# A change to a kernel

A Trainium2 kernel in raw Bass for eight cores. Each change is traced through the code before it is run; then its result is given, and at the end why.

## The inputs

From the reference program:

~~~python
D_MODEL = 1024
BATCH = 1
SEQ = 1024
DEPTH = 1
N_META = 16
HEAD_DIM = 64
CONV_WIDTH = D_MODEL // 4
CONV_HEADS = CONV_WIDTH // HEAD_DIM
CONV_K = 3
POOL_WIDTH = D_MODEL // 4
POOL_WINDOWS = (2, 4, 8, 16)
N_POOL_GROUPS = len(POOL_WINDOWS)
PG = POOL_WIDTH // N_POOL_GROUPS
ATTN_WIDTH = D_MODEL // 2
ATTN_HEADS = ATTN_WIDTH // HEAD_DIM
MIX_WIDTH = CONV_WIDTH + POOL_WIDTH + ATTN_WIDTH
IN_WIDTH = 3 * CONV_WIDTH + POOL_WIDTH + 3 * ATTN_WIDTH
D_FF = 4 * D_MODEL
Q_BLOCK = 128
EPS = 1e-6
SPLITS = (CONV_WIDTH, 2 * CONV_WIDTH, 3 * CONV_WIDTH,
          3 * CONV_WIDTH + POOL_WIDTH,
          3 * CONV_WIDTH + POOL_WIDTH + ATTN_WIDTH,
          3 * CONV_WIDTH + POOL_WIDTH + 2 * ATTN_WIDTH)
kernel_name = "hybrid_conv_pool_stickbreak_trunk"
_drawn_inputs = setup_inputs
def setup_inputs(seed: int = 0) -> dict:
    key = jax.random.key(seed)
    ks = jax.random.split(key, 12)
    f32 = jnp.float32
    nrm = lambda k, s: jax.random.normal(k, s, f32)
    return {
        "x": nrm(ks[0], (BATCH, SEQ, D_MODEL)),
        "meta_tokens": nrm(ks[1], (N_META, D_MODEL)),
        "g_mix": 1.0 + 0.02 * nrm(ks[2], (DEPTH, D_MODEL)),
        "w_in": nrm(ks[3], (DEPTH, D_MODEL, IN_WIDTH)) * D_MODEL ** -0.5,
        "w_conv": nrm(ks[4], (DEPTH, CONV_K, CONV_WIDTH)) * CONV_K ** -0.5,
        "w_pool": nrm(ks[5], (DEPTH, N_POOL_GROUPS, PG, PG)) * PG ** -0.5,
        "pool_scale": 1.0 + 0.02 * nrm(ks[6], (DEPTH, POOL_WIDTH)),
        "w_out": nrm(ks[7], (DEPTH, MIX_WIDTH, D_MODEL)) * MIX_WIDTH ** -0.5,
        "g_mlp": 1.0 + 0.02 * nrm(ks[8], (DEPTH, D_MODEL)),
        "w_up": nrm(ks[9], (DEPTH, D_MODEL, D_FF)) * D_MODEL ** -0.5,
        "w_down": nrm(ks[10], (DEPTH, D_FF, D_MODEL)) * D_FF ** -0.5,
        "g_final": 1.0 + 0.02 * nrm(ks[11], (D_MODEL,)),
    }
def setup_inputs(seed=0):
    import zlib
    import numpy as np
    out = dict(_drawn_inputs(seed))
    spreads = {}
    factors = {'meta_tokens': 2.744,
     'g_mix': 2.988,
     'pool_scale': 31.506,
     'g_mlp': 13.403,
     'g_final': 7.973}
    for name, (base, spread) in spreads.items():
        noise = np.random.default_rng([zlib.crc32(name.encode()), seed]).standard_normal(out[name].shape)
        drawn = base * np.exp(spread * noise) if base else spread * noise
        out[name] = __import__('jax').numpy.asarray(drawn.astype(out[name].dtype))
    for name, factor in factors.items():
        out[name] = (out[name] * factor).astype(out[name].dtype)
    return out
~~~

## The kernel

This version passes the check below. Parts that the changes do not touch are left out, as marked.

~~~python
from contextlib import ExitStack
import concourse.bass as bass
from concourse import mybir
F32 = mybir.dt.float32
F32R = mybir.dt.float32r
BF16 = mybir.dt.bfloat16
ALU = mybir.AluOpType
AXIS = mybir.AxisListType
ACT = mybir.ActivationFunctionType
P = 128
BANK = 512
EPS = 1e-6
CORES = 8
D, SEQ, N_META, D_FF = 1024, 1024, 16, 4096
HD, CONV, POOL, ATTN = 64, 256, 256, 512
WINDOWS = (2, 4, 8, 16)
MASKED = -float(2 ** 40)
KT = D // P
LP = N_META + SEQ
NB = SEQ // P
OWN = P // NB
HALO = 2 * OWN
PAIRS = ATTN // P
PW = 2 * P
Z_BANKS = (2, 3, 4, 7)
Z_RING = len(Z_BANKS)
Y_BANK = 5
OUT_BANKS = (6, 1)
UP_BANKS = (0, 7, 2)
TURN_BANKS = (3, 4)
H_BANKS = (3, 2, 4, 5)
SUM_BANKS = (5, 6)
V_CHUNKS = 4
Q_AT = V_CHUNKS
POOL_AT = Q_AT + PAIRS
K_AT = POOL_AT + 2
CONV_UNITS = [("cc", 0), ("cx", 0), ("cb", 0), ("cc", 1), ("cx", 1), ("cb", 1)]
CONV_AT = K_AT + PAIRS
OUT_AT = CONV_AT + len(CONV_UNITS)
DEEP_AT = OUT_AT + 3
MLP_AT = OUT_AT + KT
FG = D_FF // BANK
MLP = [("up", f, j) for j0 in (0, 2) for f in (0, 1) for j in (j0, j0 + 1)] + [("up", 2, j) for j in range(4)]
# ... lines 44 to 46 left out
CHUNKS = MLP_AT + len(MLP)
CW = 1024
WHOLE_KEYS = 3
K_SPLIT = N_META + P * WHOLE_KEYS
Q_WHOLE = PW - 2 * OWN * WHOLE_KEYS
HEAD_X = 272
HEAD_G = BANK + HEAD_X
HEAD_W = HEAD_G + D // P
ROW_RING = 4
ROW_OWN, ROW_META, ROWS = NB, NB + 1, NB + 2
G_MIX, G_MLP, SCALE, TAPS, NVEC = 0, 8, 16, 18, 24
def chunk_of(kind, f, j):
    return MLP_AT + MLP.index((kind, f, j))
def trunk(nc, head_in, xt, x_rows, vecs, w_pool, g_final, w_all, out):
    cursor = [-(-nc.sbuf_base // 64) * 64]
    def region(size):
        start = cursor[0]
        cursor[0] += -(-size // 32) * 32
        return start
    def at(name, shape, dt, offset):
        return nc.alloc_sbuf_tensor_at(name, shape, dt, offset=offset)
    XT = region(2 * KT * LP * 4)
    VR = region((NB + 1) * ATTN * 4)
    KR = region(2 * PAIRS * LP * 4)
    QR = region(2 * PAIRS * PW * 4)
    AR = region(2 * V_CHUNKS * CW * 4)
    RB = region(LP * 4)
    KF = region(2 * K_SPLIT * 4)
    RING = region(3 * 2 * CW * 4)
    RAW = region(4 * CW * 4)
    HI_LO = 2 * CW * 4
    RING_B = 3
    RING_C = 7
    FEAT = XT + RING_C * HI_LO
    xt_hl = at("xt_hl", [P, 2, KT, LP], F32R, XT)
# ... lines 82 to 86 left out
    KHALF = 2 * LP * 4
    x_pack = at("x_pack", [P, 2, KT, P], F32R, KR + 2 * KHALF)
    META_LO = 32
    x_meta = at("x_meta", [P, KT, META_LO + N_META], F32R, KR)
    v_meta = at("v_meta", [P, ATTN], F32, KR + 2048)
    diag_hi = at("diag_hi", [P, LP], F32R, KR + 4096)
    diag_lo = at("diag_lo", [P, LP], F32R, KR + 4096 + LP * 4)
    k_hl = [at(f"k_hl{p}", [P, 2, K_SPLIT], F32R, KR + p * KHALF) for p in range(PAIRS)]
    k_tail = [at(f"k_tail{p}", [P, LP - K_SPLIT], F32, KR + p * KHALF + 2 * K_SPLIT * 4) for p in range(PAIRS)]
    Q_AT_END = KR + 3 * KHALF + 2 * K_SPLIT * 4 + (LP - K_SPLIT) * 4
    q_tail = at("q_tail", [P, PAIRS, Q_WHOLE], F32, Q_AT_END)
    q_hi = at("q_hi", [P, PAIRS, PW], F32R, QR)
    q_lo = at("q_lo", [P, PAIRS, PW], F32R, QR + PAIRS * PW * 4)
    r_row = at("r_row", [P, LP], F32, RB)
    x_tok = at("x_tok", [P, D], F32, RB)
    kf = at("kf", [P, 2, K_SPLIT], F32, KF)
    ones = at("ones", [P, P], F32, KF)
# ... lines 104 to 112 left out
    later = at("later", [P, 2, 2, PW], F32, o + 20480)
# ... lines 114 to 121 left out
    g_final_b = at("g_final_b", [P, D], F32, o + 24576)
    o_sum = at("o_sum", [P, D], F32, o + 28672)
    h = at("h", [P, D], F32, VR)
    junk = at("junk", [P, D], F32, VR + 4096)
    o_buf = at("o_buf", [P, D], F32, VR + 8192)
    o_gain = at("o_gain", [P, D], F32, VR + 12288)
    o = KR + 2 * KHALF + 2 * KT * P * 4
    un = at("un", [P, NB, HALO], F32, o)
    win_a = at("win_a", [P, NB, HALO], F32, o + 1024)
    win_b = at("win_b", [P, NB, HALO], F32, o + 2048)
    pooled = at("pooled", [P, 2, P], F32, o + 3072)
    o = KR + 3 * CW * 4
    cc = at("cc", [P, NB, OWN + 2], F32, o)
    prod = at("prod", [P, NB, OWN + 2], F32, o + 576)
    r_sq = at("r_sq", [P, NB, OWN + 2], F32, o + 1152)
    conv = at("conv", [P, NB, OWN], F32, o + 1728)
# ... lines 138 to 144 left out
    raw = [at(f"raw{i}", [P, CW], F32, RAW + i * 4096) for i in range(4)]
    raw += [at(f"raw{i}", [P, CW], F32, KR + (i - 4) * 4096) for i in range(4, 7)]
    raw += [at(f"raw{i}", [P, CW], F32, KR + 2 * KHALF + (i - 7) * 4096) for i in range(7, 11)]
    EXTRA = region(3 * CW * 4)
# ... lines 149 to 151 left out
    RING_DEEP = len(ring_deep)
    def const(name, shape, dt):
        n = 1
        for s in shape[1:]:
            n *= s
        return at(name, shape, dt, region(n * (2 if dt == BF16 else 4)))
# ... lines 158 to 163 left out
    mixed = const("mixed", [P, 4, P], F32)
# ... lines 165 to 170 left out
    H_SPLITS = range(MLP_AT, MLP_AT + 6)
    RAW_AT = DEEP_AT + 1
    RAW_RING = (11, 12, 13, 14, 0, 1, 2, 3)
    RAW_DEEP = (4, 5, 6, 11, 12, 13, 14, 0, 1, 2, 7, 8, 9, 10, 3)
    def raw_slot(n):
        if n < POOL_AT:
            return n % 4
        return RAW_RING[(n - POOL_AT) % len(RAW_RING)] if n < RAW_AT else RAW_DEEP[(n - RAW_AT) % len(RAW_DEEP)]
    def raw_before(n):
        return max((i for i in range(n) if raw_slot(i) == raw_slot(n)), default=None)
    def loaded(n):
        return 16 * sum(raw_slot(i) == raw_slot(n) for i in range(n + 1))
    def parts(n):
        if n < V_CHUNKS:
            return tuple(w[:, 2 * n:2 * n + 2, :].rearrange("p k n -> p (k n)") for w in (wv_hi, wv_lo))
        hi, lo = ring_b[n % RING_B] if n < DEEP_AT else ring_deep[(n - DEEP_AT) % RING_DEEP]
        return hi[:], lo[:]
    K_CUTS = [(0, K_SPLIT), (K_SPLIT, 320), (K_SPLIT + 320, 320)]
    ROW_CUTS = [(5, N_META, BANK), (6, N_META + BANK, BANK), (7, 0, N_META)]
    K_UNITS = [("k", p, c) for p in range(PAIRS) for c in range(3)]
    UNITS = [("pool", 0), ("pool", 1)] + K_UNITS[:2] + [("map", 0)] + K_UNITS[2:] + CONV_UNITS
    UNIT_ATTN = UNITS.index(("k", 2, 0))
    UNIT_CONV = UNITS.index(("cc", 0))
    X_PARTS = [(0, 0, HEAD_X), (0, HEAD_X, 256), (0, HEAD_X + 256, LP - HEAD_X - 256)] + [(k, 0, LP) for k in range(1, KT)]
    FIRST = sum(k == 0 for k, _, _ in X_PARTS)
    WARM_STEPS = 10
    def value_raw(k):
        return head[:, 0:ATTN] if k == 0 else raw[k // 2][:, (k % 2) * ATTN:(k % 2 + 1) * ATTN]
    def x_part(i):
        k, c0, w = X_PARTS[i]
        return head[:, ATTN:ATTN + w] if i == 0 else x_raw[:, k, c0:c0 + w]
    def x_gain(k):
        return head[:, HEAD_G + k:HEAD_G + k + 1]
    TILES = [(7, 6, 5), (4,), (3,), (2,), (1,), (0,), (-1,)]
    NT = len(TILES)
    SLOTS = 2 * NT
    WHOLE_FROM = NT
    def first(b):
        return max(b, 0)
    def width(b):
        return PW - 2 * OWN * first(b)
    def rows(b):
        return P if b >= 0 else N_META
    def keys(b):
        return slice(N_META + P * b, N_META + P * (b + 1)) if b >= 0 else slice(0, N_META)
    def offset(t, b):
        return sum(2 * width(i) for i in TILES[t % NT] if i > b)
    def cols(t):
        return sum(2 * width(i) for i in TILES[t % NT])
    def trows(t):
        return rows(TILES[t % NT][-1])
    def piece(view, t, b, a):
        o = offset(t, b) + a * width(b)
        return view[0:rows(b), o:o + width(b)]
    def both(view, t, b):
        o = offset(t, b)
        return view[0:rows(b), o:o + 2 * width(b)].rearrange("p (a n) -> p a n", a=2)
    STEPS = [(u, k) for u in range(UNIT_ATTN, len(UNITS)) for k in range(KT)]
    SHARES = {-1: 12, 0: 12, 1: 12, 2: 12, 3: 8, 4: 8, 5: 8, 6: 8, 7: 8, 8: 8}
    OUT_SLOTS = {0: 10, 1: 11, 2: 12, 3: 13}
    def steps_in(s):
        begin = sum(n for i, n in SHARES.items() if i < s)
        return STEPS[begin:begin + SHARES.get(s, 0)]
    def units_in(s):
        return [u for u, k in steps_in(s) if k == KT - 1]
    def out_in(s):
        return [k for k, i in OUT_SLOTS.items() if i == s]
    def chunk_unit(u):
        kind, i = UNITS[u][:2]
        return {"pool": POOL_AT, "k": K_AT}[kind] + i if kind in ("pool", "k") else CONV_AT + u - UNIT_CONV
    def halved(u):
        return UNITS[u][0] == "k" and UNITS[u][2] == 0
    def k_rank(u):
        return sum(halved(i) for i in range(u))
    def last_unit(n):
        return max(u for u in range(len(UNITS)) if UNITS[u][0] != "map" and chunk_unit(u) == n)
    def splits_after(u):
        return [n for n in range(POOL_AT + RING_B, DEEP_AT) if last_unit(n - RING_B) == u]
    EARLY_SPLITS = {11: (0, 1), 12: (2, 3), 13: (4,)}
    def splits_in(s):
        return ([n for u in units_in(s - 1) for n in splits_after(u)] + [DEEP_AT + i for i in EARLY_SPLITS.get(s, ())])
    SPLITS = list(range(Q_AT, POOL_AT + RING_B)) + [n for u in range(UNIT_ATTN) for n in splits_after(u)]
    SPLITS += [n for s in range(SLOTS) for n in splits_in(s)] + list(range(H_SPLITS[0], CHUNKS))
    assert sorted(SPLITS) == list(range(Q_AT, CHUNKS))
    def split_rank(n):
        return SPLITS.index(n) + 1
    def quarter(i):
        return slice((i % 2) * PW, (i % 2 + 1) * PW)
    AHEAD = 4
    LAST_TURN = chunk_of("up", FG - 1, 3) + AHEAD + 4
    UP_END = {chunk_of("up", f, 3): f for f in range(FG)}
    with ExitStack() as ctx:
        psum = ctx.enter_context(nc.psum_tensor("psum", [P, 8, BANK], F32))
        def sem(name):
            return ctx.enter_context(nc.semaphore(name))
# ... lines 266 to 268 left out
        head_loaded, wv_first_made, packed, zeros_made = sem("head_loaded"), sem("wv_first_made"), sem("packed"), sem("zeros_made")
        raw_loaded = [sem(f"raw_loaded{i}") for i in range(len(raw))]
        wv_hi_done, wv_lo_done = sem("wv_hi_done"), sem("wv_lo_done")
        consts_made, tri_made, dve_step, pool_step = sem("consts_made"), sem("tri_made"), sem("dve_step"), sem("pool_step")
        hi_done, lo_done, out_used, mlp_used = sem("hi_done"), sem("lo_done"), sem("out_used"), sem("mlp_used")
        x_hi_done, x_lo_done, sq_made, sq_zero = sem("x_hi_done"), sem("x_lo_done"), sem("sq_made"), sem("sq_zero")
        row_loaded = [sem(f"row_loaded{i}") for i in range(ROW_RING)]
        ms_ready, sd_ready, diag_made, row_ready, r_ready = (
            sem("ms_ready"), sem("sd_ready"), sem("diag_made"), sem("row_ready"), sem("r_ready"))
        r_tok_made, v_meta_made = sem("r_tok_made"), sem("v_meta_made")
        v_ready, v_saved = sem("v_ready"), sem("v_saved")
        q_part, q_saved, q_turned, q_hi_made, q_lo_made, q_tail_made = (
            sem("q_part"), sem("q_saved"), sem("q_turned"), sem("q_hi_made"), sem("q_lo_made"), sem("q_tail_made"))
        proj_ready, proj_free, k_hi_made, k_lo_made = sem("proj_ready"), sem("proj_free"), sem("k_hi_made"), sem("k_lo_made")
# ... lines 283 to 285 left out
        later_zero, later_added, sp_hi_made = sem("later_zero"), sem("later_added"), sem("sp_hi_made")
# ... lines 287 to 296 left out
        o_made = [sem("o_made0"), sem("o_made1")]
        def used(n):
            if n < POOL_AT:
                return q_part, n - Q_AT + 1
            if n < OUT_AT:
                return proj_ready, last_unit(n) + 1
            if n < MLP_AT - 2:
                return out_used, n - OUT_AT + 1
            if n < MLP_AT:
                return part_ready, 2
            kind, f, j = MLP[n - MLP_AT]
            if kind == "up" and j == 3:
                return up_ready, f + 1
            return mlp_used, sum(MLP[i][0] == "down" or MLP[i][2] < 3 for i in range(n - MLP_AT + 1))
        block = ctx.enter_context(nc.Block())
        @block.sync
        def _(sp_eng):
            def load_chunk(n):
                before = raw_before(n)
                if before is not None and before < V_CHUNKS:
                    sp_eng.wait_ge(wv_lo_done, 2 * before + 2)
                elif before is not None:
                    sp_eng.wait_ge(lo_done, split_rank(before))
                elif raw_slot(n) == 14:
                    sp_eng.wait_ge(v_ready, NB + 1)
                elif 4 <= raw_slot(n) < 11:
                    sp_eng.wait_ge(z_ready, NT if raw_slot(n) < 7 else SLOTS)
                sp_eng.dma_start(raw[raw_slot(n)][:], w_all[n]).then_inc(raw_loaded[raw_slot(n)], 16)
            def load_x(i):
                k, c0, w = X_PARTS[i]
                sp_eng.dma_start(x_raw[:, k, c0:c0 + w], xt[:, k, c0:c0 + w]).then_inc(x_loaded[i], 16)
            def load_row(i):
                if i >= ROW_RING:
                    sp_eng.wait_ge(sq_made, i - ROW_RING + 1)
                n = N_META if i == ROW_META else P
                sp_eng.dma_start(row[i % ROW_RING][0:n, :], x_rows[i, 0:n, :]).then_inc(row_loaded[i % ROW_RING], 16)
            sp_eng.dma_start(head[:], head_in).then_inc(head_loaded, 16)
            for i in range(1, FIRST):
                load_x(i)
            sp_eng.dma_start(raw[0][:, ATTN:CW], w_all[0, :, ATTN:CW]).then_inc(raw_loaded[0], 16)
            sp_eng.wait_ge(head_loaded, 16)
            load_x(FIRST)
            for j in range(1, V_CHUNKS):
                load_chunk(j)
                load_x(FIRST + 2 * j - 1)
                load_x(FIRST + 2 * j)
            sp_eng.dma_start(vec[:], vecs).then_inc(vec_loaded, 16)
            sp_eng.wait_ge(consts_made, 1)
            for g in range(len(WINDOWS)):
                r = (g % 2) * HD
# ... lines 347 to 360 left out
            for n in range(2):
                sp_eng.wait_ge(o_made[n], 1)
                sp_eng.dma_start(out[:, n * BANK:(n + 1) * BANK], o_buf[:, n * BANK:(n + 1) * BANK]).then_inc(stored, 16)
            sp_eng.wait_ge(stored, 32)
        @block.gpsimd
        def _(pool):
            steps = [0]
            def link(ins):
                steps[0] += 1
                ins.then_inc(pool_step, 1)
                pool.wait_ge(pool_step, steps[0])
            nc.gpsimd.memset(pool_w[:], 0.0).then_inc(consts_made, 1)
            link(nc.gpsimd.memset(ones[:], 1.0))
            for eye in (ident, ident_bf):
# ... lines 375 to 381 left out
            link(nc.gpsimd.memset(neg_f[:], -1.0))
            nc.gpsimd.affine_select(out=neg_f[:], in_=neg_f[:], compare_op=ALU.is_gt, fill=0.0, base=1,
                                    pattern=[[-1, P]], channel_multiplier=1).then_inc(consts_made, 1)
            pool.wait_ge(wv_lo_done, 1)
            for q in (q_hi, q_lo):
                nc.gpsimd.memset(q[:].bitcast(F32), 0.0).then_inc(consts_made, 1)
            pool.wait_ge(x_lo_done, len(X_PARTS))
            nc.gpsimd.memset(q_tail[:], 0.0).then_inc(consts_made, 1)
            def split_k(u):
                _, p, c = UNITS[u]
                c0, w = K_CUTS[c]
                pool.wait_ge(k_hi_made, k_rank(u) + 1)
                nc.gpsimd.tensor_tensor(k_hl[p][:, 1, c0:c0 + w], kf[:, k_rank(u) % 2, 0:w], k_hl[p][:, 0, c0:c0 + w].bitcast(F32),
                                        ALU.subtract).then_inc(k_lo_made, 1)
            pool.wait_ge(v_ready, NB + 1)
            nc.gpsimd.memset(later[:], 0.0).then_inc(later_zero, 1)
            for u in range(UNIT_ATTN):
                if halved(u):
                    split_k(u)
            for u in units_in(-1):
                if halved(u):
                    split_k(u)
            def add_later(t):
                g, n = t // NT, t % NT
                for i, b in enumerate(TILES[n]):
# ... lines 407 to 410 left out
                    if i == 0:
                        if t == NT:
                            pool.wait_ge(s_ready, NT)
                            nc.gpsimd.memset(later[:], 0.0).then_inc(later_zero, 1)
                        pool.wait_ge(later_zero, g + 1)
                        pool.wait_ge(sp_made, t + 1)
                        if n:
                            pool.wait_ge(later_added, g * (NT - 1) + n)
                            pool.wait_ge(s_ready, t)
                            pool.wait_ge(l_lo_made, min(t, NT) - 1)
                    else:
                        pool.wait_ge(pool_step, steps[0])
                    old = later[:, n % 2 if i == 0 else (n + 1) % 2, :, o:PW]
                    ins = nc.gpsimd.tensor_tensor(later[:, (n + 1) % 2, :, o:PW], old, src, ALU.add)
# ... lines 425 to 436 left out
        def _(act):
            def split_hi(n):
                act.wait_ge(raw_loaded[raw_slot(n)], loaded(n))
                if n >= DEEP_AT + RING_C:
                    act.wait_ge(*used(n - RING_DEEP))
                elif n >= DEEP_AT:
                    act.wait_ge(proj_ready, len(UNITS))
                elif n >= Q_AT + RING_B:
                    act.wait_ge(*used(n - RING_B))
                nc.scalar.activation(parts(n)[0], raw[raw_slot(n)][:], ACT.Copy).then_inc(hi_done, 1)
            def square(i):
                n = N_META if i == ROW_META else P
                col = 0 if i == ROW_META else i + 1
                act.wait_ge(row_loaded[i % ROW_RING], 16 * (i // ROW_RING + 1))
                act.wait_ge(sq_zero, 1)
                v = row[i % ROW_RING][0:n, :]
                nc.scalar.activation(v, v, ACT.Square, accum_out=r_tok[0:n, col:col + 1]).then_inc(sq_made, 1)
            nc.scalar.preload_act_table_set("sqrt_and_others")
            for k in range(KT):
                if k == 1 or k and k % 2 == 0:
                    act.wait_ge(raw_loaded[raw_slot(k // 2)], loaded(k // 2))
                if k >= 1:
                    nc.scalar.activation(wv_hi[:, k, :], value_raw(k), ACT.Copy).then_inc(wv_hi_done, 1)
                for i, (kk, c0, w) in enumerate(X_PARTS):
                    if kk != k:
                        continue
                    act.wait_ge(head_loaded if i == 0 else x_loaded[i], 16)
                    nc.scalar.activation(xt_hl[:, 0, k, c0:c0 + w], x_part(i), ACT.Copy, scale=x_gain(k)).then_inc(x_hi_done, 1)
            for i in range(ROW_RING):
                square(i)
# ... lines 467 to 476 left out
            def save_v(b, n):
                act.wait_ge(v_ready, n + 1)
                nc.scalar.activation(v_all[:, b + 1, :], psum[:, b, :], ACT.Copy, scale=r_tok[:, b + 1:b + 2]).then_inc(v_saved, 1)
# ... lines 480 to 492 left out
            def k_high(u):
                _, p, c = UNITS[u]
                c0, w = K_CUTS[c]
                act.wait_ge(proj_free, u + 1)
                nc.scalar.activation(k_hl[p][:, 0, c0:c0 + w], kf[:, k_rank(u) % 2, 0:w], ACT.Copy).then_inc(k_hi_made, 1)
            def queries_hi():
                act.wait_ge(q_turned, 1)
                act.wait_ge(consts_made, 11)
                for j in range(2):
                    r = slice(HD * j, HD * (j + 1))
                    nc.scalar.activation(q_tail[r, :, :].rearrange("p a (b t) -> p a b t", t=2 * OWN)[..., j * OWN:(j + 1) * OWN],
                                         psum[r, 4, :].rearrange("p (a b t) -> p a b t", a=PAIRS, b=NB)[:, :, WHOLE_KEYS:, :],
                                         ACT.Copy, scale=HD ** -0.5).then_inc(q_tail_made, 1)
                    nc.scalar.activation(q_hi[r, :, :].rearrange("p a (b t) -> p (a b) t", b=NB)[:, :, j * OWN:(j + 1) * OWN],
                                         psum[r, 4, :].rearrange("p (b t) -> p b t", t=OWN), ACT.Copy,
                                         scale=HD ** -0.5).then_inc(q_hi_made, 1)
# ... lines 509 to 534 left out
            def weights(t):
                act.wait_ge(s_ready, t + 1)
                if t >= 2:
                    act.wait_ge(a_used, t - 1)
                r, w = trows(t), cols(t)
                src, dst = psum[0:r, Z_BANKS[t % Z_RING], 0:w], a_buf[0:r, t % 2, 0:w]
                nc.scalar.activation(dst, src, ACT.Exp).then_inc(a_made, 1)
            def features_hi(g):
                act.wait_ge(a_used, NT * (g + 1))
                if g == 0:
                    act.wait_ge(z_ready, NT)
                else:
                    act.wait_ge(proj_ready, len(UNITS))
                for j in range(2):
                    r = slice(HD * j, HD * (j + 1))
                    dst = feat_attn[g][r, 0].rearrange("p a (b t) -> p (a b) t", b=NB)
                    src = psum[r, Y_BANK, :].rearrange("p (b t) -> p b t", t=2 * OWN)[:, :, j * OWN:(j + 1) * OWN]
                    nc.scalar.activation(dst, src, ACT.Copy).then_inc(y_hi_made, 1)
# ... lines 553 to 566 left out
            def turned_hi(i):
                act.wait_ge(hf_made, i + 1)
                nc.scalar.activation(ht_hi[:, 2 * i:2 * i + 2, :].rearrange("p k t -> p (k t)"), hf[:, i // 2, quarter(i)],
                                     ACT.Copy).then_inc(ht_hi_made, 1)
            def mt_high(f):
                act.wait_ge(m_turned, f + 1)
                if f >= 2:
                    act.wait_ge(*used(chunk_of("down", f - 2, 3)))
                nc.scalar.activation(mt_hi[:, f % 2, :], psum[:, TURN_BANKS[f % 2], :], ACT.Copy).then_inc(mt_hi_made, 1)
# ... lines 576 to 613 left out
        def _(dve):
            steps = [0]
            def link(ins):
                steps[0] += 1
                ins.then_inc(dve_step, 1)
                dve.wait_ge(dve_step, steps[0])
            def split_lo(n):
                hi, lo = parts(n)
                dve.wait_ge(hi_done, split_rank(n))
                nc.vector.tensor_tensor(lo, raw[raw_slot(n)][:], hi.bitcast(F32), ALU.subtract).then_inc(lo_done, 1)
            nc.vector.memset(r_tok[:], 0.0).then_inc(sq_zero, 1)
            nc.vector.memset(zeros_bf[:], 0.0).then_inc(zeros_made, 1)
            dve.wait_ge(head_loaded, 16)
            nc.vector.tensor_copy(wv_hi[:, 0, :], value_raw(0)).then_inc(wv_first_made, 1)
            for k in range(KT):
# ... lines 629 to 633 left out
                for i, (kk, c0, w) in enumerate(X_PARTS):
# ... lines 635 to 637 left out
                    nc.vector.scalar_tensor_tensor(xt_hl[:, 1, k, c0:c0 + w], x_part(i), x_gain(k), xt_hl[:, 0, k, c0:c0 + w].bitcast(F32),
                                                   ALU.mult, ALU.subtract).then_inc(x_lo_done, 1)
            dve.wait_ge(consts_made, 2)
            nc.vector.tensor_scalar(neg_one[:], ones[:], -1.0, None, ALU.mult).then_inc(tri_made, 1)
            nc.vector.tensor_copy(ones_r[:], ones[:])
            dve.wait_ge(x_lo_done, len(X_PARTS))
            for x in range(2):
                src = xt_hl[:, x, :, N_META:LP].rearrange("p k (b t) -> p k b t", t=P)[..., P - OWN:P]
                nc.vector.tensor_copy(x_pack[:, x].rearrange("p k (b t) -> p k b t", t=OWN), src.bitcast(F32)).then_inc(packed, 1)
            for x, c in ((0, slice(0, META_LO)), (1, slice(META_LO, META_LO + N_META))):
                src = xt_hl[:, x, :, 0:c.stop - c.start]
                nc.vector.tensor_copy(x_meta[:, :, c], src.bitcast(F32)).then_inc(packed, 1)
            dve.wait_ge(consts_made, 8)
            nc.vector.tensor_copy(neg_tri[:], neg_f[:]).then_inc(tri_made, 1)
            dve.wait_ge(vec_loaded, 16)
            def own(n):
                return r_row[:, N_META:LP].rearrange("p (b t) -> p b t", t=P)[:, :, P - n:P]
            def unit_psum(u, n):
                return psum[:, u % 2, 0:NB * n].rearrange("p (b t) -> p b t", b=NB)
            split_lo(Q_AT)
            dve.wait_ge(sq_made, ROWS)
            nc.vector.tensor_scalar(r_tok[:], r_tok[:], 1.0 / D, EPS, ALU.mult, ALU.add).then_inc(ms_ready, 1)
            dve.wait_ge(sd_ready, 1)
            nc.vector.reciprocal(r_tok[:], r_tok[:]).then_inc(r_tok_made, 1)
# ... lines 662 to 664 left out
            for r, d in ((r_tok_hi, diag_hi), (r_tok_lo, diag_lo)):
                nc.vector.tensor_tensor(d[:, N_META:LP].rearrange("p (b t) -> p b t", t=P),
                                        r[:, 1:NB + 1].bitcast(F32).unsqueeze(2).broadcast_to([P, NB, P]),
                                        ident[:].unsqueeze(1).broadcast_to([P, NB, P]), ALU.mult).then_inc(diag_made, 1)
                nc.vector.tensor_scalar(d[0:N_META, 0:N_META], ident[0:N_META, 0:N_META], r[0:N_META, 0:1].bitcast(F32), None,
                                        ALU.mult).then_inc(diag_made, 1)
            for n in (Q_AT + 1, Q_AT + 2):
                split_lo(n)
            dve.wait_ge(v_meta_made, 1)
            nc.vector.tensor_tensor(v_meta[0:N_META, :], v_meta[0:N_META, :], psum[0:N_META, 2, :], ALU.add).then_inc(v_meta_made, 1)
            split_lo(Q_AT + 3)
            split_lo(POOL_AT)
# ... lines 677 to 682 left out
            def save_k(u):
                _, p, c = UNITS[u]
                c0, w = K_CUTS[c]
                dve.wait_ge(proj_ready, u + 1)
                if halved(u):
                    if k_rank(u) >= 2:
                        dve.wait_ge(k_lo_made, k_rank(u) - 1)
                    dst = kf[:, k_rank(u) % 2, 0:w]
                else:
                    dst = k_tail[p][:, c0 - K_SPLIT:c0 - K_SPLIT + w]
                nc.vector.tensor_tensor(dst, psum[:, u % 2, 0:w], r_row[:, c0:c0 + w], ALU.mult).then_inc(proj_free, 1)
            def queries_lo():
                for j in range(2):
                    r = slice(HD * j, HD * (j + 1))
                    hi, lo = (q[r, :, :].rearrange("p a (b t) -> p (a b) t", b=NB)[:, :, j * OWN:(j + 1) * OWN]
                              for q in (q_hi, q_lo))
                    dve.wait_ge(q_hi_made, j + 1)
                    nc.vector.scalar_tensor_tensor(lo, psum[r, 4, :].rearrange("p (b t) -> p b t", t=OWN), HD ** -0.5,
                                                   hi.bitcast(F32), ALU.mult, ALU.subtract).then_inc(q_lo_made, 1)
            def mix_pool(u, j):
                link(nc.vector.tensor_tensor(un[:], unit_psum(u, HALO), own(HALO), ALU.mult))
                nc.vector.sem_inc(proj_free, 1)
                H = HALO
# ... lines 706 to 712 left out
                    ins = nc.vector.scalar_tensor_tensor(
                        pooled[r, j, :].rearrange("p (b t) -> p b t", b=NB), sums[r, :, OWN:H], 1.0 / WINDOWS[2 * j + i],
                        un[r, :, OWN:H], ALU.mult, ALU.subtract)
                    link(ins)
                nc.vector.sem_inc(pooled_made, 1)
            def mix_conv(u, kind, j):
                n = OWN if kind == "cb" else OWN + 2
                both = psum[:, u % 2, 0:2 * NB * n].rearrange("p (s b t) -> p b t s", s=2, b=NB)
                if (kind, j) == ("cc", 0):
                    dve.wait_ge(z_ready, NT)
                    link(nc.vector.tensor_tensor(r_sq[:], own(OWN + 2), own(OWN + 2), ALU.mult))
                dst = {"cc": cc, "cx": prod, "cb": mixed[:, j, :].rearrange("p (b t) -> p b t", b=NB)}[kind]
                link(nc.vector.tensor_reduce(dst[:], both, AXIS.X, ALU.add))
                nc.vector.sem_inc(proj_free, 1)
                if kind == "cc":
                    link(nc.vector.tensor_tensor(cc[:], cc[:], r_sq[:], ALU.mult))
                elif kind == "cx":
                    link(nc.vector.tensor_tensor(prod[:], prod[:], cc[:], ALU.mult))
                else:
                    link(nc.vector.tensor_tensor(dst, dst, conv[:], ALU.mult))
            def convolve(j):
                w = [vec[:, TAPS + 3 * j + i:TAPS + 3 * j + i + 1] for i in range(3)]
                link(nc.vector.tensor_scalar(conv[:], prod[:, :, 0:OWN], w[0], None, ALU.mult))
                for i in (1, 2):
                    link(nc.vector.scalar_tensor_tensor(conv[:], prod[:, :, i:i + OWN], w[i], conv[:], ALU.mult, ALU.add))
                link(nc.vector.tensor_tensor(conv[:], conv[:], own(OWN), ALU.mult))
            def save_mixer(u):
                kind, j = UNITS[u]
                dve.wait_ge(proj_ready, u + 1)
                if kind == "map":
                    for j in range(2):
                        link(nc.vector.tensor_scalar(mixed[:, 2 + j, :], psum[:, u % 2, j * P:(j + 1) * P],
                                                     vec[:, SCALE + j:SCALE + j + 1], None, ALU.mult))
                    nc.vector.sem_inc(proj_free, 1)
                elif kind == "pool":
                    mix_pool(u, j)
                else:
                    mix_conv(u, kind, j)
            def split_mixed():
                dve.wait_ge(proj_ready, len(UNITS))
                link(nc.vector.tensor_copy(feat_mixed[:, 0], mixed[:]))
                nc.vector.tensor_tensor(feat_mixed[:, 1], mixed[:], feat_mixed[:, 0].bitcast(F32),
                                        ALU.subtract).then_inc(mixed_split, 1)
# ... lines 756 to 789 left out
            def features_lo(g):
                for j in range(2):
                    r = slice(HD * j, HD * (j + 1))
                    hi = feat_attn[g][r, 0].rearrange("p a (b t) -> p (a b) t", b=NB)
                    lo = feat_attn[g][r, 1].rearrange("p a (b t) -> p (a b) t", b=NB)
                    src = psum[r, Y_BANK, :].rearrange("p (b t) -> p b t", t=2 * OWN)[:, :, j * OWN:(j + 1) * OWN]
                    dve.wait_ge(y_hi_made, 2 * g + j + 1)
                    nc.vector.tensor_tensor(lo, src, hi.bitcast(F32), ALU.subtract).then_inc(y_lo_made, 1)
# ... lines 798 to 816 left out
            def add_h(i):
                c = slice(i * PW, (i + 1) * PW)
                dve.wait_ge(part_ready, i // 2 + 1)
                nc.vector.tensor_tensor(h[:, c], psum[:, OUT_BANKS[i // 2], quarter(i)], x_tok[:, c], ALU.add).then_inc(h_added, 1)
            def gain_h(i):
                g = vec[:, G_MLP + 2 * i:G_MLP + 2 * i + 2].unsqueeze(2).broadcast_to([P, 2, P])
                dve.wait_ge(h_turned, i + 1)
                nc.vector.tensor_tensor(hf[:, i // 2, quarter(i)].rearrange("p (k t) -> p k t", k=2),
                                        psum[:, H_BANKS[i], 0:PW].rearrange("p (k t) -> p k t", k=2), g,
                                        ALU.mult).then_inc(hf_made, 1)
            def turned_lo(i):
                hi = ht_hi[:, 2 * i:2 * i + 2, :].rearrange("p k t -> p (k t)")
                dve.wait_ge(ht_hi_made, i + 1)
                nc.vector.tensor_tensor(ht_lo[:, 2 * i:2 * i + 2, :].rearrange("p k t -> p (k t)"), hf[:, i // 2, quarter(i)],
                                        hi.bitcast(F32), ALU.subtract).then_inc(ht_lo_made, 1)
            def mt_low(f):
                dve.wait_ge(mt_hi_made, f + 1)
                nc.vector.tensor_tensor(mt_lo[:, f % 2, :], psum[:, TURN_BANKS[f % 2], :], mt_hi[:, f % 2, :].bitcast(F32),
                                        ALU.subtract).then_inc(mt_lo_made, 1)
# ... lines 836 to 873 left out
        def _(pe):
            def wait_chunk(n):
                pe.wait_ge(lo_done, split_rank(n))
            def value_step(b, bank, k):
                c, m = keys(b), rows(b)
                for i, (x, w) in enumerate(((0, wv_hi), (0, wv_lo), (1, wv_hi))):
                    ins = nc.tensor.matmul(psum[0:m, bank, :], xt_hl[:, x, k, c], w[:, k, :], start=(k == 0 and i == 0),
                                           stop=(k == KT - 1 and i == 2))
                if k == KT - 1:
                    ins.then_inc(v_ready, 1)
            def row_stats():
                pe.wait_ge(diag_made, 4)
                pe.wait_ge(v_saved, NB)
                for bank, c0, w in ROW_CUTS:
                    n = N_META if w == N_META else P
                    for i, d in enumerate((diag_hi, diag_lo)):
                        ins = nc.tensor.matmul(psum[:, bank, 0:w], ones_r[0:n, :], d[0:n, c0:c0 + w], start=(i == 0), stop=(i == 1))
                ins.then_inc(row_ready, 1)
# ... lines 892 to 912 left out
            def own_columns(x, n):
                return x[..., N_META:LP].rearrange("p s (b t) -> p s b t", t=P)[:, :, :, P - n:P]
            pe.wait_ge(v_saved, 4)
            def queries(j):
                n = Q_AT + j
                wait_chunk(n)
                hi, lo = parts(n)
                for k in (2 * j, 2 * j + 1):
                    c = slice((k % 2) * ATTN, (k % 2 + 1) * ATTN)
                    for i, (x, w) in enumerate(((0, hi), (0, lo), (1, hi))):
                        ins = nc.tensor.matmul(psum[:, 3, :], x_pack[:, x, k, :], w[:, c], start=(k == 0 and i == 0),
                                               stop=(k == KT - 1 and i == 2))
                ins.then_inc(q_part, 1)
            for j in range(PAIRS - 1):
                queries(j)
            row_stats()
            queries(PAIRS - 1)
            def turn_q():
                pe.wait_ge(q_saved, 1)
                pe.wait_ge(v_saved, 5)
                for p in range(PAIRS):
                    ins = nc.tensor.transpose(psum[:, 4, p * P:(p + 1) * P], q_tok[:, p * P:(p + 1) * P], ident[:])
                ins.then_inc(q_turned, 1)
            def project(u, k):
                if UNITS[u][0] == "map":
                    if k == 0:
                        pe.wait_ge(pooled_made, 2)
                        pe.wait_ge(map_loaded, 16 * len(WINDOWS))
                        pe.wait_ge(proj_free, u - 1)
                        for j in range(2):
                            ins = nc.tensor.matmul(psum[:, u % 2, j * P:(j + 1) * P], pool_w[:, j, :], pooled[:, j, :],
                                                   start=True, stop=True, skip_group_check=True)
                        ins.then_inc(proj_ready, 1)
                    return
                kind, n = UNITS[u][0], chunk_unit(u)
                if k == 0:
                    wait_chunk(n)
                    if u >= 2:
                        pe.wait_ge(proj_free, u - 1)
                    else:
                        pe.wait_ge(v_saved, u + 1)
                hi, lo = (w[:, k * P:(k + 1) * P] for w in parts(n))
                if kind == "k":
                    c0, w = K_CUTS[UNITS[u][2]]
                    dst, x_hi, x_lo = psum[:, u % 2, 0:w], xt_hl[:, 0, k, c0:c0 + w], xt_hl[:, 1, k, c0:c0 + w]
                    passes = ((hi, x_hi), (hi, x_lo), (lo, x_hi))
                elif kind == "pool":
                    x = own_columns(xt_hl[:, :, k, :], HALO)
                    dst = psum[:, u % 2, 0:NB * HALO]
                    passes = ((hi, x[:, 0]), (hi, x[:, 1]), (lo, x[:, 0]))
                else:
                    t = OWN if kind == "cb" else OWN + 2
                    x, n_hi = own_columns(xt_hl[:, :, k, :], t), NB * t
                    nc.tensor.matmul(psum[:, u % 2, 0:2 * n_hi], hi, x, start=(k == 0), stop=(k == KT - 1), skip_group_check=True)
                    ins = nc.tensor.matmul(psum[:, u % 2, 0:n_hi], lo, x[:, 0], start=False, stop=(k == KT - 1),
                                           skip_group_check=True)
                    passes = ()
                for i, (w, x) in enumerate(passes):
                    ins = nc.tensor.matmul(dst, w, x, start=(k == 0 and i == 0), stop=(k == KT - 1 and i == len(passes) - 1))
                if k == KT - 1:
                    ins.then_inc(proj_ready, 1)
            def logits(t):
                g, bank = t // NT, Z_BANKS[t % Z_RING]
# ... lines 976 to 1095 left out
            def turn_h(i):
                pe.wait_ge(h_added, i + 1)
                pe.wait_ge(a_made, SLOTS)
                for k in range(2):
                    c = i * PW + k * P
                    ins = nc.tensor.transpose(psum[:, H_BANKS[i], k * P:(k + 1) * P], h[:, c:c + P], ident[:])
                ins.then_inc(h_turned, 1)
            def up(f, j):
                n = chunk_of("up", f, j)
                wait_chunk(n)
                pe.wait_ge(ht_lo_made, j + 1)
                if j == 0 and f >= 3:
                    pe.wait_ge(relu_made, f - 2)
                hi, lo = parts(n)
                for k in range(2):
                    for i, (x, w) in enumerate(((ht_hi, hi), (ht_hi, lo), (ht_lo, hi))):
                        ins = nc.tensor.matmul(psum[:, UP_BANKS[f % 3], :], x[:, 2 * j + k, :], w[:, k * BANK:(k + 1) * BANK],
                                               start=(j == 0 and k == 0 and i == 0), stop=(j == 3 and k == 1 and i == 2))
                ins.then_inc(up_ready if j == 3 else mlp_used, 1)
            def turn_m(f):
                pe.wait_ge(m_squared, f + 1)
                if f >= 2:
                    pe.wait_ge(mt_lo_made, f - 1)
                else:
                    pe.wait_ge(ht_lo_made, 2 * f + 2)
                for k in range(4):
                    ins = nc.tensor.transpose(psum[:, TURN_BANKS[f % 2], k * P:(k + 1) * P], m_buf[:, f % 2, k * P:(k + 1) * P], ident[:])
                ins.then_inc(m_turned, 1)
# ... lines 1124 to 1162 left out
def program(nc):
    def array(name, shape, kind="ExternalInput"):
        return nc.dram_tensor(name, shape, F32, kind=kind).ap()
    trunk(nc, array("head", [P, HEAD_W]), array("xt", [P, KT, LP]), array("x_rows", [ROWS, P, D]), array("vecs", [P, NVEC]),
          array("w_pool", [len(WINDOWS), HD, HD]), array("g_final", [D]), array("w_all", [CHUNKS, P, CW]),
          array("out", [P, D], "ExternalOutput"))
    return nc
# ... lines 1170 to 1173 left out
    def tiles(w):
        return np.asarray(w).reshape(-1, P, w.shape[-1]).transpose(1, 0, 2)
    def flat(w):
        return np.ascontiguousarray(w).reshape(P, CW)
# ... lines 1178 to 1181 left out
    for kind, j in [("pool", 0), ("pool", 1)] + [("k", p) for p in range(PAIRS)] + CONV_UNITS:
        chunks.append(flat(win[:, :, col[kind] + j * P:col[kind] + (j + 1) * P]))
    chunks += [flat(wout[:, k, :]) for k in range(KT)]
    for kind, f, j in MLP:
# ... lines 1186 to 1217 left out
~~~

## The check

Each version is built for the chip and then run in the instruction-level simulator with its race detector on. The run must end, and the outputs must be finite and agree with the reference within bounds. A version can fail by a data race, a semaphore race, a deadlock, NaN or inf, wrong values, a read of memory that it has not written, or a refusal by the build. The simulator fills memory that was never written with NaN and refuses most reads of bytes that still belong to an earlier tile.

## Change 1, to the kernel above

~~~diff
--- before.py
+++ after.py
@@ -93,8 +93,10 @@
     diag_lo = at("diag_lo", [P, LP], F32R, KR + 4096 + LP * 4)
     k_hl = [at(f"k_hl{p}", [P, 2, K_SPLIT], F32R, KR + p * KHALF) for p in range(PAIRS)]
     k_tail = [at(f"k_tail{p}", [P, LP - K_SPLIT], F32, KR + p * KHALF + 2 * K_SPLIT * 4) for p in range(PAIRS)]
-    Q_AT_END = KR + 3 * KHALF + 2 * K_SPLIT * 4 + (LP - K_SPLIT) * 4
-    q_tail = at("q_tail", [P, PAIRS, Q_WHOLE], F32, Q_AT_END)
+    K_END = 2 * K_SPLIT * 4 + (LP - K_SPLIT) * 4
+    q_tail = at("q_tail", [P, PAIRS, Q_WHOLE], F32, KR + 2 * KHALF + K_END)
+    OWN_X = NB * (OWN + 2)
+    x_own = [at("x_own0", [P, KT // 2, OWN_X], F32, KR + 3 * KHALF + K_END), at("x_own1", [P, KT // 2, OWN_X], F32, region(KT // 2 * OWN_X * 4))]
     q_hi = at("q_hi", [P, PAIRS, PW], F32R, QR)
     q_lo = at("q_lo", [P, PAIRS, PW], F32R, QR + PAIRS * PW * 4)
     r_row = at("r_row", [P, LP], F32, RB)
@@ -125,7 +127,7 @@
     junk = at("junk", [P, D], F32, VR + 4096)
     o_buf = at("o_buf", [P, D], F32, VR + 8192)
     o_gain = at("o_gain", [P, D], F32, VR + 12288)
-    o = KR + 2 * KHALF + 2 * KT * P * 4
+    o = KR + 3 * KHALF
     un = at("un", [P, NB, HALO], F32, o)
     win_a = at("win_a", [P, NB, HALO], F32, o + 1024)
     win_b = at("win_b", [P, NB, HALO], F32, o + 2048)
@@ -244,14 +246,18 @@
         return sum(halved(i) for i in range(u))
     def last_unit(n):
         return max(u for u in range(len(UNITS)) if UNITS[u][0] != "map" and chunk_unit(u) == n)
+    def whole(n):
+        return CONV_AT <= n < OUT_AT
+    def ring_turn(n):
+        return n - RING_B - (len(CONV_UNITS) if n >= OUT_AT else 0)
     def splits_after(u):
-        return [n for n in range(POOL_AT + RING_B, DEEP_AT) if last_unit(n - RING_B) == u]
-    EARLY_SPLITS = {11: (0, 1), 12: (2, 3), 13: (4,)}
+        return [n for n in range(POOL_AT + RING_B, CONV_AT) if last_unit(ring_turn(n)) == u]
+    EARLY_SPLITS = {2: (-3,), 3: (-2,), 5: (-1,), 11: (0, 1), 12: (2, 3), 13: (4,)}
     def splits_in(s):
         return ([n for u in units_in(s - 1) for n in splits_after(u)] + [DEEP_AT + i for i in EARLY_SPLITS.get(s, ())])
     SPLITS = list(range(Q_AT, POOL_AT + RING_B)) + [n for u in range(UNIT_ATTN) for n in splits_after(u)]
     SPLITS += [n for s in range(SLOTS) for n in splits_in(s)] + list(range(H_SPLITS[0], CHUNKS))
-    assert sorted(SPLITS) == list(range(Q_AT, CHUNKS))
+    assert sorted(SPLITS) == [n for n in range(Q_AT, CHUNKS) if not whole(n)]
     def split_rank(n):
         return SPLITS.index(n) + 1
     def quarter(i):
@@ -272,6 +278,7 @@
         consts_made, tri_made, dve_step, pool_step = sem("consts_made"), sem("tri_made"), sem("dve_step"), sem("pool_step")
         hi_done, lo_done, out_used, mlp_used = sem("hi_done"), sem("lo_done"), sem("out_used"), sem("mlp_used")
         x_hi_done, x_lo_done, sq_made, sq_zero = sem("x_hi_done"), sem("x_lo_done"), sem("sq_made"), sem("sq_zero")
+        own_made = sem("own_made")
         row_loaded = [sem(f"row_loaded{i}") for i in range(ROW_RING)]
         ms_ready, sd_ready, diag_made, row_ready, r_ready = (
             sem("ms_ready"), sem("sd_ready"), sem("diag_made"), sem("row_ready"), sem("r_ready"))
@@ -315,6 +322,8 @@
                 before = raw_before(n)
                 if before is not None and before < V_CHUNKS:
                     sp_eng.wait_ge(wv_lo_done, 2 * before + 2)
+                elif before is not None and whole(before):
+                    sp_eng.wait_ge(*used(before))
                 elif before is not None:
                     sp_eng.wait_ge(lo_done, split_rank(before))
                 elif raw_slot(n) == 14:
@@ -385,16 +394,16 @@
             pool.wait_ge(wv_lo_done, 1)
             for q in (q_hi, q_lo):
                 nc.gpsimd.memset(q[:].bitcast(F32), 0.0).then_inc(consts_made, 1)
-            pool.wait_ge(x_lo_done, len(X_PARTS))
+            pool.wait_ge(q_part, PAIRS)
             nc.gpsimd.memset(q_tail[:], 0.0).then_inc(consts_made, 1)
+            pool.wait_ge(v_ready, NB + 1)
+            nc.gpsimd.memset(later[:], 0.0).then_inc(later_zero, 1)
             def split_k(u):
                 _, p, c = UNITS[u]
                 c0, w = K_CUTS[c]
                 pool.wait_ge(k_hi_made, k_rank(u) + 1)
                 nc.gpsimd.tensor_tensor(k_hl[p][:, 1, c0:c0 + w], kf[:, k_rank(u) % 2, 0:w], k_hl[p][:, 0, c0:c0 + w].bitcast(F32),
                                         ALU.subtract).then_inc(k_lo_made, 1)
-            pool.wait_ge(v_ready, NB + 1)
-            nc.gpsimd.memset(later[:], 0.0).then_inc(later_zero, 1)
             for u in range(UNIT_ATTN):
                 if halved(u):
                     split_k(u)
@@ -442,7 +451,7 @@
                 elif n >= DEEP_AT:
                     act.wait_ge(proj_ready, len(UNITS))
                 elif n >= Q_AT + RING_B:
-                    act.wait_ge(*used(n - RING_B))
+                    act.wait_ge(*used(ring_turn(n)))
                 nc.scalar.activation(parts(n)[0], raw[raw_slot(n)][:], ACT.Copy).then_inc(hi_done, 1)
             def square(i):
                 n = N_META if i == ROW_META else P
@@ -644,6 +653,10 @@
             for x in range(2):
                 src = xt_hl[:, x, :, N_META:LP].rearrange("p k (b t) -> p k b t", t=P)[..., P - OWN:P]
                 nc.vector.tensor_copy(x_pack[:, x].rearrange("p k (b t) -> p k b t", t=OWN), src.bitcast(F32)).then_inc(packed, 1)
+            for x, src in enumerate((xt_hl[:, :, :KT // 2, N_META:LP], xt_hl[:, :, KT // 2:, N_META:LP])):
+                src = src.bitcast(F32).rearrange("p x k (b t) -> p x k b t", t=P)[..., P - OWN - 2:P]
+                dst = x_own[x][:].rearrange("p k (b t) -> p k b t", t=OWN + 2)
+                nc.vector.tensor_tensor(dst, src[:, 0], src[:, 1], ALU.add).then_inc(own_made, 1)
             for x, c in ((0, slice(0, META_LO)), (1, slice(META_LO, META_LO + N_META))):
                 src = xt_hl[:, x, :, 0:c.stop - c.start]
                 nc.vector.tensor_copy(x_meta[:, :, c], src.bitcast(F32)).then_inc(packed, 1)
@@ -716,20 +729,17 @@
                     link(ins)
                 nc.vector.sem_inc(pooled_made, 1)
             def mix_conv(u, kind, j):
-                n = OWN if kind == "cb" else OWN + 2
-                both = psum[:, u % 2, 0:2 * NB * n].rearrange("p (s b t) -> p b t s", s=2, b=NB)
+                src = unit_psum(u, OWN + 2)
                 if (kind, j) == ("cc", 0):
                     dve.wait_ge(z_ready, NT)
                     link(nc.vector.tensor_tensor(r_sq[:], own(OWN + 2), own(OWN + 2), ALU.mult))
-                dst = {"cc": cc, "cx": prod, "cb": mixed[:, j, :].rearrange("p (b t) -> p b t", b=NB)}[kind]
-                link(nc.vector.tensor_reduce(dst[:], both, AXIS.X, ALU.add))
+                if kind == "cc":
+                    link(nc.vector.tensor_tensor(cc[:], src, r_sq[:], ALU.mult))
+                elif kind == "cx":
+                    link(nc.vector.tensor_tensor(prod[:], src, cc[:], ALU.mult))
+                else:
+                    link(nc.vector.tensor_tensor(mixed[:, j, :].rearrange("p (b t) -> p b t", b=NB), src[:, :, 2:], conv[:], ALU.mult))
                 nc.vector.sem_inc(proj_free, 1)
-                if kind == "cc":
-                    link(nc.vector.tensor_tensor(cc[:], cc[:], r_sq[:], ALU.mult))
-                elif kind == "cx":
-                    link(nc.vector.tensor_tensor(prod[:], prod[:], cc[:], ALU.mult))
-                else:
-                    link(nc.vector.tensor_tensor(dst, dst, conv[:], ALU.mult))
             def convolve(j):
                 w = [vec[:, TAPS + 3 * j + i:TAPS + 3 * j + i + 1] for i in range(3)]
                 link(nc.vector.tensor_scalar(conv[:], prod[:, :, 0:OWN], w[0], None, ALU.mult))
@@ -946,27 +956,30 @@
                     return
                 kind, n = UNITS[u][0], chunk_unit(u)
                 if k == 0:
-                    wait_chunk(n)
+                    if whole(n):
+                        pe.wait_ge(raw_loaded[raw_slot(n)], loaded(n))
+                        pe.wait_ge(own_made, 2)
+                    else:
+                        wait_chunk(n)
                     if u >= 2:
                         pe.wait_ge(proj_free, u - 1)
                     else:
                         pe.wait_ge(v_saved, u + 1)
+                if whole(n):
+                    ins = nc.tensor.matmul(psum[:, u % 2, 0:OWN_X], raw[raw_slot(n)][:, k * P:(k + 1) * P], x_own[k // (KT // 2)][:, k % (KT // 2), :],
+                                           start=(k == 0), stop=(k == KT - 1))
+                    if k == KT - 1:
+                        ins.then_inc(proj_ready, 1)
+                    return
                 hi, lo = (w[:, k * P:(k + 1) * P] for w in parts(n))
                 if kind == "k":
                     c0, w = K_CUTS[UNITS[u][2]]
                     dst, x_hi, x_lo = psum[:, u % 2, 0:w], xt_hl[:, 0, k, c0:c0 + w], xt_hl[:, 1, k, c0:c0 + w]
                     passes = ((hi, x_hi), (hi, x_lo), (lo, x_hi))
-                elif kind == "pool":
+                else:
                     x = own_columns(xt_hl[:, :, k, :], HALO)
                     dst = psum[:, u % 2, 0:NB * HALO]
                     passes = ((hi, x[:, 0]), (hi, x[:, 1]), (lo, x[:, 0]))
-                else:
-                    t = OWN if kind == "cb" else OWN + 2
-                    x, n_hi = own_columns(xt_hl[:, :, k, :], t), NB * t
-                    nc.tensor.matmul(psum[:, u % 2, 0:2 * n_hi], hi, x, start=(k == 0), stop=(k == KT - 1), skip_group_check=True)
-                    ins = nc.tensor.matmul(psum[:, u % 2, 0:n_hi], lo, x[:, 0], start=False, stop=(k == KT - 1),
-                                           skip_group_check=True)
-                    passes = ()
                 for i, (w, x) in enumerate(passes):
                     ins = nc.tensor.matmul(dst, w, x, start=(k == 0 and i == 0), stop=(k == KT - 1 and i == len(passes) - 1))
                 if k == KT - 1:
~~~

### Trace

1. The hunks, in order.
 - Layout: `q_tail` moves to KR+2·KHALF+K_END. `x_own0` takes its old place and `x_own1` a new 2304-byte region.
 - `un`, `win_a`, `win_b` and `pooled` move to KR+3·KHALF.
 - `whole`, `ring_turn`, `splits_after`, `EARLY_SPLITS` and the assert: chunks 14–19 are no longer split.
 - New semaphore `own_made`.
 - `load_chunk`: a slot that held a whole chunk waits `used(before)`.
 - GpSimd: the `q_tail` memset waits `q_part`; the `later` memset moves above a definition.
 - `split_hi`: uses `ring_turn`.
 - DVE: two adds build `x_own`.
 - `mix_conv`: reads one 144-column sum, with no reduce.
 - `project`: one fp32 matmul per k from `raw` and `x_own`.

2. Layout in bytes from KR. KHALF = 8320, K_SPLIT = 400, K_END = 3200 + 2560 = 5760. `q_tail` is 4·160·4 = 2560, so it covers 22400..24960, ending exactly at 3·KHALF. `x_own0` is 4·144·4 = 2304 and covers 30720..33024, inside the 33280-byte region. `k_tail2` ends at 22400 and `k_tail3` at 30720, so both new places touch only the ends of pair tensors. `un` to `pooled` cover 24960..29056, clear of `q_tail`.

3. Does `q_tail` hit `x_pack` (16640..24832)? It does, in 22400..24832. Readers of `x_pack` are the `queries(j)` matmuls; each call ends in `ins.then_inc(q_part, 1)`. The memset now waits `q_part` ≥ 4, all four calls. The Trainium skill (TensorE page) states that matmuls complete in program order, so the count covers them. Closed by `pool.wait_ge(q_part, PAIRS)`.

4. Can that wait close a cycle? `q_part` needs `row_stats` and the Q splits; printed DVE waits before them ask for `consts_made` 2 and 8. The memset gives the eleventh, which `queries_hi` waits for after `q_turned`, itself after `q_saved`. GpSimd's earlier increments come before the new wait. The `later` memset is not reordered against any instruction, because only a `def` changed place. No cycle in the printed waits.

5. `un` now lies on `k_hl3` and part of `k_tail3`. `pooled` is read by unit 4 (map). `k_hl3` is first written for unit 12 and `k_tail3` for unit 13, both behind later `proj_ready` counts of the same in-order PE. The window steps are linked on DVE. No overlap in time.

6. `x_own` writes. The source `xt_hl[:, :, :4, 16:1040]` becomes [128,2,4,8,18]; `src[:, 0]` and `src[:, 1]` are [128,4,8,18], three free dims, which is the 3-D pattern of tensor_tensor. Both inputs start at partition 0, so no quadrant hazard. The destination is [128,4,8,18] of 144 columns per k. The second add covers k 4..7. Both follow `dve.wait_ge(x_lo_done, len(X_PARTS))`, the same wait that guards `x_pack` in KR. Any raw x data kept in KR has been consumed by then. Each add increments `own_made`; PE waits 2 before its first whole unit.

7. Values. `xt_hl` hi + lo is the gained x; the fp32 sum times fp32 `raw` gives the product directly. Operands are fp32 on both sides, [128,128] stationary and [128,144] moving, output 144 ≤ 512 columns. The start flag is only at k = 0 in bank u % 2. `project` takes `x_own[k // 4][:, k % 4, :]`: k = 0 gives tensor 0 row 0, k = 5 tensor 1 row 1, k = 7 row 3. Correct.

8. `mix_conv`: `unit_psum(u, 18)` views 144 columns as [8,18], the same b,t order. cc takes r², cx multiplies by cc, and cb takes `src[:, :, 2:]`, the last 16 of 18, into `mixed`. The results equal the old ones. `proj_free` now follows the linked op that reads PSUM, and PE waits `proj_free` ≥ u−1 before reusing the bank. One PSUM input per op, which is legal.

9. Chunk numbers: pool 8–9, k 10–13, conv 14–19, out 20–27, DEEP_AT 23, MLP 28. `SPLITS`: 4–10; then 11 (unit 0), 12 (unit 1), 13 (unit 5); then slot 2: 20, slot 3: 21, slot 5: 22, slots 11–13: 23–27; then 28 on. The sorted list is every chunk but 14–19, so the assert holds.

10. Ring reuse: 20 % 3 = 2, last held by 11 = `ring_turn(20)`; 21 takes the place of 12, and 22 that of 13. Their last units are 8, 11 and 14. Steps by slot end: 12, 24, 36, 48 for slots −1..2, then 8 more each. Unit 11 ends in slot 0, unit 14 in slot 2. Splits in slots 2, 3 and 5 therefore follow them.

11. Raw reuse: conv 14–19 occupy slots 2, 3, 11, 12, 13, 14. Successors are 22, 23, 27, 28, 29, 30, waiting `proj_ready` 16..21. PE waits `raw_loaded[2]` ≥ loaded(14) = 48 (chunks 2, 6, 14), and the next increment there cannot start until unit 15 has finished. Could split 22 in slot 5 hang? It needs unit 15, which ends at step 56, slot 3; unit 15 needs only `proj_free` 14. The wait for `z_ready` 7 in cc keeps its place. No cycle on the printed lines; the slot loops are left out.

12. Late overwrite of `x_own0`: raw10 covers KR+28928..33024 and overlaps it. Its load waits `z_ready` SLOTS, the fourteenth, while the conv steps end in slot 8. If chunks are issued in number order, chunk 30 also made that queue wait `proj_ready` 21 before chunk 37. The load loop and `logits` are left out; this is safe unless the fourteenth logits come before slot 8, which four Z banks make implausible. `x_own1` has its own bytes.

13. Space: the printed regions sum to 66560+18432+33280+8192+32768+4160+3200+24576+16384+12288 = 219840, plus 2304 = 222144, plus `mixed` 2048 = 224192. Other constants and the base are left out, so the total cannot be formed. Against 224 KiB = 229376, 5184 bytes remain for them. Putting only half of `x_own` in a new region is tight but not over on what is printed.

14. Weighing: no fault is found. The residual risks are the SBUF total and the hidden slot loops. The riskiest access is the `q_tail` memset over `x_pack`, closed by `pool.wait_ge(q_part, PAIRS)`; next is raw reuse, closed by `sp_eng.wait_ge(*used(before))`. The forecast is a pass.

Verdict before the run: it passes the check (chance of passing: 82 in 100).

### Result

The version passed the check. It also gave the right result on a Trainium2 chip.

## Why change 1 passed

A near version failed with a data race:

~~~text
RaceCondition: Single-core race (core 0)
WRITE(un_103) without proper synchronization with prior op WRITE(q_tail_71) which is Pool instruction #21, but this WRITE is only synchronized with Pool instructions through #18.
Prior Instruction I-420 :  PL Memset wait:S[q_part]>=4 out=[dt.float32@q_tail_71_set:[[640, 128], [1, 640]]] mode=Const constant=0  update:S[consts_made]++1
Current Instruction I-1189 : DVE TensorTensor wait:S[proj_ready]>=1 out=[dt.float32@un_103_set:[[256, 128], [1, 256]]] in=[dt.float32@psum_set:[[4096, 128], [1, 256]], dt.float32@r_row_76_set+112:[[1040, 128], [128, 8], [1, 32]]] op=AluOpType.mult  update:S[dve_step]++1
~~~

From that version to this one:

~~~diff
--- before.py
+++ after.py
@@ -128,5 +128,5 @@
     o_buf = at("o_buf", [P, D], F32, VR + 8192)
     o_gain = at("o_gain", [P, D], F32, VR + 12288)
-    o = KR + 2 * KHALF + 2 * KT * P * 4
+    o = KR + 3 * KHALF
     un = at("un", [P, NB, HALO], F32, o)
     win_a = at("win_a", [P, NB, HALO], F32, o + 1024)
~~~

The easiest place to break is the last 128 bytes of `q_tail`. The change moves `q_tail` to `KR + 2 * KHALF + K_END`, that is KR+16640+5760 = KR+22400. Its 4·160·4 = 2560 bytes end at KR+24960.

The old base `o = KR + 2 * KHALF + 2 * KT * P * 4` puts `un` at KR+24832. The near version keeps it, so `un` and `q_tail` share KR+24832 to KR+24960. The message names that pair: I-420, the Pool memset of `q_tail`, and I-1189, the DVE write of `un`. I-1189 waits `proj_ready` ≥ 1 and is ordered only through Pool instruction #18, while the memset is #21. Its own wait, `S[q_part]>=4`, orders it after the `x_pack` readers, not before `un`.

`o = KR + 3 * KHALF` starts `un` at KR+24960, where `q_tail` ends, so the pair shares no byte and needs no wait. In the kernel before the change, `q_tail` started at KR+30720, clear of `un` to `pooled`.

The rule, from the message: two writes to the same bytes need an order. The overlap comes from the code. On a chip (not run for the near version), the write of `un` after the memset would likely also spoil zeros that `queries_hi` leaves in place.

The trace in hindsight. The forecast was right. Step 2 decided it: `q_tail` covers 22400..24960 and `un` starts at 24960, "clear of `q_tail`". The weighing named the memset over `x_pack` as riskiest instead; the near run broke at `un`.

Step 11 is false in "unit 15 needs only `proj_free` 14": it also waits `raw_loaded[2]` ≥ 48 and `own_made` ≥ 2. Step 8 is false in "The results equal the old ones": the old passes left out `lo` times the low part of x. Step 5 is inexact in "`un` now lies on `k_hl3` and part of `k_tail3`": `un` alone ends at KR+25984, inside `k_hl3`, and of the four buffers only `pooled` (KR+28032 to KR+29056) reaches `k_tail3`, which starts at KR+28160.

Steps 12 and 13 rested on left-out lines: the load loop and `logits`, and the remaining constants. Step 12's "implausible" was a guess. The pass settles that the space fits, and in the simulator that nothing hangs and no race is reported; the chip run gave the right result.

To carry over. When a buffer moves inside a region shared by hand-placed offsets, compare its byte end with the start of every neighbour there, and where bytes overlap look for a wait that orders that very pair.
